# A change to a kernel

A Trainium2 kernel in raw Bass. Each change is traced through the code before it is run; then its result is given, and at the end why.

## The inputs

From the reference program:

~~~python
D_MODEL = 1024
BATCH = 1
SEQ = 256
DEPTH = 1
D_RNN = 1024
RNN_BLOCKS = 8
RNN_BLOCK_W = D_RNN // RNN_BLOCKS
CONV_W = 4
LRU_C = 8.0
N_HEADS = 8
HEAD_DIM = 128
D_ATTN = N_HEADS * HEAD_DIM
ROT_DIM = HEAD_DIM // 4
ROPE_THETA = 500000.0
DILATED_GROUPS = ((128, 1), (512, 4), (2048, 16))
NEG_INF = -1e30
IN_WIDTHS = (D_RNN, D_RNN, D_ATTN, D_ATTN, D_ATTN, D_ATTN, D_MODEL, D_MODEL)
D_IN = sum(IN_WIDTHS)
IN_SPLITS = [int(s) for s in np.cumsum(IN_WIDTHS)[:-1]]
NORM_EPS = 1e-6
DEPTH_2 = 2
PLE_DIM = 256
D_FF = 2816
EPS = 1e-6
ROPE_THETA_2 = 10000.0
RET_THETA = 10000.0
N_NORMS = 7
A_HEADS = 4
A_DK = 128
A_DV = 128
A_CHUNK = 64
B_Q_HEADS = 8
B_KV_HEADS = 2
B_HEAD_DIM = 64
B_WINDOW = 128
B_BLOCK = 128
C_HEADS = 4
C_DK = 256
C_DV = 512
C_CHUNK = 128
N_EVEN = (DEPTH_2 + 1) // 2
N_ODD = DEPTH_2 // 2
A_KW = A_HEADS * A_DK
A_VW = A_HEADS * A_DV
B_QW = B_Q_HEADS * B_HEAD_DIM
B_KW = B_KV_HEADS * B_HEAD_DIM
EVEN_IN = 2 * A_KW + 2 * A_VW + B_QW + 2 * B_KW
def setup_inputs(seed=0):
    out = dict(first_inputs(seed))
    for name, value in second_inputs(seed + 1).items():
        if name != "x":
            out[name + "_2"] = value
    return out
def setup_inputs(seed=0):
    import zlib
    import numpy as np
    out = dict(_drawn_inputs(seed))
    spreads = {}
    factors = {'g_norm': 8.0,
     'b_mod': 4.484,
     'b_gate': 27.388,
     'conv_b': 7.419,
     'b_a': 63.762,
     'b_x': 50.495,
     'hgrn_lb_2': 6.031}
    for name, (base, spread) in spreads.items():
        noise = np.random.default_rng([zlib.crc32(name.encode()), seed]).standard_normal(out[name].shape)
        drawn = base * np.exp(spread * noise) if base else spread * noise
        out[name] = __import__('jax').numpy.asarray(drawn.astype(out[name].dtype))
    for name, factor in factors.items():
        out[name] = (out[name] * factor).astype(out[name].dtype)
    return out
~~~

## The kernel

This version passes the check below. Parts that the changes do not touch are left out, as marked.

~~~python
import math
from contextlib import ExitStack
import numpy as np
import concourse.bass as bass
from concourse import mybir
from concourse.alu_op_type import AluOpType as ALU
F32 = mybir.dt.float32
F32R = mybir.dt.float32r
I32 = mybir.dt.int32
ACT = mybir.ActivationFunctionType
AX_X = mybir.AxisListType.X
P = 128
SEQ, D = 256, 1024
TOK = SEQ // P
KC = D // P
UNIT = 2048
RING = 4
BANK = 512
EPS = 1e-6
# ... lines 20 to 22 left out
CONV_W = 4
LRU_C = 8.0
FF = 2816
FF_TILES = FF // 256
FF_GROUPS = FF_TILES // 2
FF_CHUNKS = FF // P
# ... lines 29 to 31 left out
C_HEADS, C_DK, C_DV = 4, 256, 512
# ... lines 33 to 40 left out
U_EVEN_IN, U_EVEN_OUT, U_ODD_IN, U_ODD_OUT = 11, 4, 24, 8
# ... lines 42 to 46 left out
G_Q, G_K, G_XZ0, G_V, G_ZA, G_XZ1, G_GR, G_GA, G_OA, G_OR, G_WO = range(11)
SLOTS = 8 * 11
HEAD_SLOT = 38
GATE_R, GATE_I = (33, 57), (35, 59)
# ... lines 51 to 57 left out
def build(nc, io):
    with ExitStack() as ctx:
        def sem(name):
            return ctx.enter_context(nc.semaphore(name))
# ... lines 62 to 64 left out
        def sb(name, shape, dtype=F32):
            at = base[0]
            base[0] += (4 * int(np.prod(shape[1:])) + 31) // 32 * 32
            assert base[0] <= nc.sbuf_usable_end, (name, base[0], nc.sbuf_usable_end)
            return placed(name, shape, dtype, at)
# ... lines 70 to 73 left out
        xn = sb("xn", [P, TOK, D])
        feed_hi = sb("feed_hi", [P, KC, SEQ], F32R)
        feed_lo = sb("feed_lo", [P, KC, SEQ], F32R)
        g_at = base[0]
        gpre = sb("gpre", [P, D])
        gpost = sb("gpost", [P, D])
# ... lines 80 to 90 left out
        om_lb = sb("om_lb", [P, A_HEADS])
# ... lines 92 to 97 stand in the diff
        ssm = sb("ssm", [P, 4, 4])
# ... lines 99 to 125 left out
        v1 = sb("v1", [P, TOK, D])
# ... lines 127 to 152 left out
        hid_hi = sb("hid_hi", [P, FF_CHUNKS, SEQ], F32R)
        hid_lo = sb("hid_lo", [P, FF_CHUNKS, SEQ], F32R)
        sgl = sb("sgl", [P, TOK, 2, 256])
        hid = sb("hid", [P, TOK, 2, 256])
        pp = sb("pp", [P, TOK, D])
# ... lines 158 to 171 left out
        va = sb("va", [P, TOK, BANK])
        sga2 = sb("sga2", [P, TOK, A_HEADS, P])
        ymix_at = base[0]
        ymix = sb("ymix", [P, TOK, D])
# ... lines 176 to 182 left out
        vb = sb("vb", [P, TOK, P])
# ... lines 184 to 188 left out
        vc = sb("vc", [P, TOK, C_HEADS, C_DV])
# ... lines 190 to 193 left out
        acc = [ctx.enter_context(nc.psum_tensor(f"acc{t}", [P, 2 * BANK], F32)) for t in range(TOK)]
        turn = ctx.enter_context(nc.psum_tensor("turn", [P, 2, BANK], F32))
        aux = ctx.enter_context(nc.psum_tensor("aux", [P, 2, BANK], F32))
# ... lines 197 to 200 left out
        even_loaded, odd_loaded = sem("even_loaded"), sem("odd_loaded")
        pre_loaded, post_loaded = sem("pre_loaded"), sem("post_loaded")
# ... lines 203 to 212 left out
        acc_free = [sem(f"acc_free{t}") for t in range(TOK)]
        turned = [sem(f"turned{i}") for i in range(2)]
        moved = [sem(f"moved{i}") for i in range(2)]
# ... lines 216 to 221 stand in the diff
        angles_ready, lam_abs, lam_exp = sem("angles_ready"), sem("lam_abs"), sem("lam_exp")
# ... lines 223 to 235 left out
        silu_done = sem("silu_done")
        v_ready = sem("v_ready")
# ... lines 238 to 241 left out
        sq_ready, sqm_ready, rstdm_ready, silu_ready, gated = (
            sem("sq_ready"), sem("sqm_ready"), sem("rstdm_ready"), sem("silu_ready"), sem("gated"))
        ple_gate, ple_mul, ple_hi, ple_lo = sem("ple_gate"), sem("ple_mul"), sem("ple_hi"), sem("ple_lo")
        def lanes(t):
            return slice(P * t, P * t + P)
        def chunks(ap, n=4):
# ... lines 248 to 258 stand in the diff
                    n["u"] += 1
                    if u >= U_TOTAL:
                        return
                    more = 0 if it is None else it
                    act.wait_ge(loaded[u % RING], more * 16 + 16 * (raw_of(u) // RING + 1))
                    if u >= RING:
                        act.wait_ge(unit_used, more * RING + (u - RING + 1))
                    act.activation(whi[:, u % RING, :], raw[:, u % RING, :], ACT.Copy).then_inc(hi_ready, 1)
# ... lines 267 to 274 left out
            def mix():
                n["mix"] += 1
                act.wait_ge(mix_ready, n["mix"])
            def square_sum(src, junk):
# ... lines 279 to 284 stand in the diff
                act.wait_ge(turned[b], (0 if it is None else it) + (k + 1))
                return b
            def feed(dst, t, parts=2):
                for i in range(parts):
                    b = next_turn()
                    act.activation(dst[:, 4 * i:4 * i + 4, lanes(t)],
                                   turn[:, b, :].rearrange("p (c s) -> p c s", c=4), ACT.Copy).then_inc(fed_hi, 1)
            def after_h():
                n["h"] += 1
                act.wait_ge(h_ready, n["h"])
            def load_gains(dst, src, signal):
                act.dma_start(dst[:, :], src.partition_broadcast(P)).then_inc(signal, 16)
# ... lines 297 to 409 left out
            for s in range(SLOTS + 1):
# ... lines 411 to 415 left out
                if j in (5, 6, 7) or (j == 0 and s):
# ... lines 417 to 423 stand in the diff
                if j == 3 and s > 8:
# ... lines 425 to 443 left out
            feed(feed_hi, 0)
            def ffn(second, layer):
# ... lines 446 to 460 stand in the diff
                    act.dma_start(bias_b[:, :], io["bias_b"]).then_inc(even_loaded, 16)
                    act.dma_start(mask_a[:, :], io["mask_a"]).then_inc(even_loaded, 16)
                    act.dma_start(reset_a[:, :], io["reset_a"].partition_broadcast(P)).then_inc(even_loaded, 16)
                    act.dma_start(sink_b[:, :], io["sinks"].partition_broadcast(P)).then_inc(even_loaded, 16)
                    act.dma_start(onorm_a[:, :], io["onorm_a"].partition_broadcast(P)).then_inc(even_loaded, 16)
                else:
# ... lines 467 to 477 stand in the diff
                hi()
# ... lines 479 to 488 left out
                n.update(u=start["u"] + RING * loops, used=start["used"] + RING * loops,
                         first=start["first"] + loops, tb=start["tb"] + 2 * loops,
# ... lines 491 to 502 stand in the diff
                    hi()
# ... lines 504 to 562 stand in the diff
                n["tb"] += 2
# ... lines 564 to 579 stand in the diff
                act.wait_ge(b_ready, 1)
                act.activation(eb[:, :, :], ff[:, :, :], ACT.Exp).then_inc(ea_ready, 1)
                act.activation(ks[:, :, :], ff[:, :, :], ACT.Exp, scale=-1.0).then_inc(ea_ready, 1)
                act.wait_ge(ebd_in, 1)
# ... lines 584 to 591 stand in the diff
# ... lines 592 to 604 left out
                for t in range(TOK):
                    n["e"][t] += 1
                    mix()
# ... lines 608 to 630 stand in the diff
                            hi(3)
                        if which < 2:
# ... lines 633 to 639 left out
                for pair in range(2):
                    for t in range(TOK):
# ... lines 642 to 646 left out
                        act.activation(xn[:, t, C_DV:], acc[t][:, C_DV:], ACT.Square,
                                       accum_out=ssm[:, i, 1:2]).then_inc(sqm_ready, 1)
                for pair in range(2):
# ... lines 650 to 656 stand in the diff
# ... lines 657 to 662 left out
        def _(sp):
# ... lines 664 to 690 left out
            with sp.Fori(U_IN // RING + 1, U_TOTAL // RING) as it:
                for j in range(RING):
                    sp.wait_ge(lo_ready, it * RING + (j + 1 - RING))
                    sp.dma_start(raw[:, j, :], io["units"][bass.ds(it * RING + (N_MOD1 + N_MOD2 + j), 1)][0])\
                        .then_inc(loaded[j], 16)
# ... lines 696 to 708 stand in the diff
                pool.wait_ge(pool_step, n["step"])
            def rstd(times=1):
                for _ in range(times):
                    i = n["ss"] % 4
                    n["ss"] += 1
                    pool.wait_ge(ss_ready, n["ss"])
# ... lines 715 to 720 stand in the diff
                step(pool.tensor_scalar(msm[:, i, 0:heads], ssm[:, i, 0:heads], 1.0 / width, EPS,
# ... lines 722 to 728 left out
            for half in range(2):
# ... lines 730 to 732 left out
# ... lines 733 to 740 stand in the diff
                pool.tensor_tensor(sga2[:, t, :, :], sga2[:, t, :, :],
                                   onorm_a[:, :].rearrange("p (o d) -> p o d", o=1).to_broadcast([P, A_HEADS, P]),
# ... lines 743 to 752 stand in the diff
                    pool.wait_ge(acc_free[t], gates_at[TOK * pair + t])
                    part = sgc[:, t, 2 * pair:2 * pair + 2, :]
                    pool.tensor_tensor(part, part,
                                       onorm_c[:, :].rearrange("p (o d) -> p o d", o=1).to_broadcast([P, 2, C_DV]),
# ... lines 757 to 763 stand in the diff
        def _(dve):
            n = {"u": 0, "e": [0, 0], "first": 0, "used": 0, "tb": 0, "fed": 0, "rs": 0, "step": 0, "silu": 0,
                 "h": 0, "ple": 0, "post": 0, "pre": 0, "aux": 0, "att": 0}
            def mark(ins):
                n["step"] += 1
                ins.then_inc(dve_step, 1)
            def settle():
                dve.wait_ge(dve_step, n["step"])
            def lo(times=1, it=None):
                for _ in range(times):
                    u = n["u"]
                    n["u"] += 1
                    if u >= U_TOTAL:
                        return
                    dve.wait_ge(hi_ready, u + 1 if it is None else it * RING + (u + 1))
                    dve.tensor_tensor(wlo[:, u % RING, :], raw[:, u % RING, :],
                                      whi[:, u % RING, :].bitcast(F32), ALU.subtract).then_inc(lo_ready, 1)
# ... lines 781 to 802 left out
            def feed(dst, hi_part, t, parts=2):
                for i in range(parts):
                    b = next_turn()
                    n["fed"] += 1
                    dve.wait_ge(fed_hi, n["fed"])
                    part = (slice(None), slice(4 * i, 4 * i + 4), lanes(t))
                    dve.tensor_tensor(dst[part], turn[:, b, :].rearrange("p (c s) -> p c s", c=4),
                                      hi_part[part].bitcast(F32), ALU.subtract).then_inc(moved[b], 1)
            def next_rstd():
                i = n["rs"] % 4
# ... lines 813 to 838 stand in the diff
# ... lines 839 to 961 left out
            def block1_sums(g, t):
# ... lines 963 to 986 left out
                elif g == G_WO:
                    sums(t)
                    dve.wait_ge(gateb_moved, 1)
# ... lines 990 to 995 stand in the diff
                        dve.wait_ge(post_loaded, 16)
# ... lines 997 to 1074 left out
            for s in range(SLOTS + 1):
# ... lines 1076 to 1079 left out
                    block1_sums(g, 0)
# ... lines 1081 to 1087 stand in the diff
                    block1_turned(g, 0)
# ... lines 1089 to 1119 left out
            def ffn(second, layer):
                def mul(t, it=None, tiles=2, units=RING):
                    no_sums(t, units)
# ... lines 1123 to 1129 stand in the diff
                    n["fed"] += 1
                    dve.wait_ge(fed_hi, n["fed"] if it is None else it * 2 + n["fed"])
                    at = slice(4 * g, 4 * g + count) if it is None else bass.ds(it * 4 + 4 * g, 4)
                    dve.tensor_tensor(hid_lo[:, at, lanes(t)],
                                      turn[:, b, 0:P * count].rearrange("p (c s) -> p c s", c=count),
                                      hid_hi[:, at, lanes(t)].bitcast(F32), ALU.subtract).then_inc(moved[b], 1)
# ... lines 1136 to 1163 left out
                if second:
                    no_sums(0)
# ... lines 1166 to 1182 stand in the diff
                    no_sums(t)
                    n["ple"] += 1
                    dve.wait_ge(ple_gate, n["ple"])
# ... lines 1186 to 1212 stand in the diff
                no_sums(0)
# ... lines 1214 to 1326 left out
            def odd():
                feed(feed_lo, feed_hi, 1)
                def attend(a):
                    n["aux"] += 1
                    dve.wait_ge(aux_ready, n["aux"])
                    dve.tensor_tensor(att_c[:, a, :], aux[:, a % 2, 0:3 * P], decay[:, a, :], ALU.mult)\
                        .then_inc(aux_read, 1)
                for which in range(6):
                    for t in range(TOK):
                        no_sums(t)
# ... lines 1337 to 1342 stand in the diff
                        if t == 0:
                            lo(3)
# ... lines 1345 to 1354 stand in the diff
                    for t in range(TOK):
# ... lines 1356 to 1378 left out
            ffn(True, 1)
# ... lines 1380 to 1386 stand in the diff
                n["e"][t] += 1
# ... lines 1388 to 1423 left out
            def turns(parts, it=None):
                b, k = n["tb"] % 2, n["tb"] // 2
                n["tb"] += 1
                if k:
                    pe.wait_ge(moved[b], k if it is None else it + k)
                for i, part in enumerate(parts):
                    last = pe.transpose(turn[:, b, P * i:P * i + P], part, ident[:, :])
                last.then_inc(turned[b], 1)
# ... lines 1432 to 1434 left out
            def feed_rows(rows, signal=None, name=None):
                if signal is not None:
                    n[name] += 1
# ... lines 1438 to 1443 stand in the diff
                for t in range(TOK):
# ... lines 1445 to 1451 stand in the diff
                    if t == 0 and len(kinds) and hooks[2] is not None:
                        hooks[2]()
            def group_deep(count, xh, xl, chunk, first, last, hooks):
                u0 = n["u"]
                n["u"] += count
                for t in range(TOK):
                    if first:
# ... lines 1459 to 1465 stand in the diff
                    if t == 0 and hooks[2] is not None:
# ... lines 1467 to 1478 left out
            def block1_turns(g, t):
                if g in (G_Q, G_K):
                    feed_rows(xn[:, t, :], staged_dve, "dve")
                elif g in (G_XZ0, G_XZ1):
# ... lines 1483 to 1485 left out
                    pe.wait_ge(acc_free[t], g + 1)
                    turns(chunks(xn[:, t, BANK:D]))
# ... lines 1488 to 1495 stand in the diff
# ... lines 1496 to 1533 left out
            for s in range(SLOTS):
# ... lines 1535 to 1568 left out
# ... lines 1569 to 1584 stand in the diff
# ... lines 1585 to 1587 left out
                group_wide(["wide"] * 2, [lambda: hidden(FF_GROUPS - 1, 1), lambda: hidden(FF_GROUPS, 0, 2), None])
# ... lines 1589 to 1619 stand in the diff
                    pe.wait_ge(staged_act, n["act"])
                    turns(chunks(xn[:, t, 0:BANK]))
                    pe.wait_ge(acc_free[t], n["e"][t])
                    turns(chunks(xn[:, t, BANK:D]))
                def rotated(t):
                    n["dve"] += 1
                    pe.wait_ge(staged_dve, n["dve"])
                    turns(chunks(xn[:, t, 0:BANK]))
# ... lines 1628 to 1634 stand in the diff
                pe.wait_ge(keys_ready, 1)
# ... lines 1636 to 1689 left out
            def odd():
                nothing = lambda: None
                def rotated(t):
                    return lambda: feed_rows(xn[:, t, :], staged_dve, "dve")
                def attend(heads):
                    for a in heads:
                        n["aux"] += 1
                        pe.wait_ge(aux_read, n["aux"] - 2)
                        for c in range(2):
                            pe.matmul(aux[:, a % 2, 0:SEQ], kcT[:, 2 * a + c, 0:P], qcT[:, 2 * a + c, :],
                                      start=(c == 0), stop=(c == 1))
                        for c in range(2):
                            last = pe.matmul(aux[:, a % 2, SEQ:3 * P], kcT[:, 2 * a + c, P:], qcT[:, 2 * a + c, P:],
                                             start=(c == 0), stop=(c == 1))
                        last.then_inc(aux_ready, 1)
                def first_heads():
# ... lines 1706 to 1712 stand in the diff
                group_wide(["wide"] * 4, [nothing, nothing, None])
# ... lines 1714 to 1753 left out
    count = ((c - s >= 0) & (c - s <= 128)).astype(np.int64)
# ... lines 1755 to 1779 left out
    half = [slice(0, BANK), slice(BANK, D)]
# ... lines 1781 to 1783 left out
    units = [w_mod[:, 0:2 * D].reshape(-1, P, UNIT)] + [wide_units(w) for w in order] + [deep_units(w_mod[:, 2 * D:])]
# ... lines 1785 to 1789 left out
    for layer in range(2):
# ... lines 1791 to 1797 left out
    units = np.concatenate(units)
# ... lines 1799 to 1819 left out
    io = {name: nc.dram_tensor(f"in_{name}", y.shape, mybir.dt.from_np(y.dtype), kind="ExternalInput").ap()
          for name, y in arrays.items()}
# ... lines 1822 to 1825 left out
~~~

## The check

Each version is built for the chip and then run in the instruction-level simulator with its race detector on. The run must end, and the outputs must be finite and agree with the reference within bounds. A version can fail by a data race, a semaphore race, a deadlock, NaN or inf, wrong values, a read of memory that it has not written, or a refusal by the build. The simulator fills memory that was never written with NaN and refuses most reads of bytes that still belong to an earlier tile. The race detector takes semaphore waits and drains, with what follows from them, as order. Queue order serves between TensorE's matmuls and transposes, except in the row-tile case below; on another engine it does not order a compute instruction's write after an earlier compute instruction's read, whatever the distance. It also counts as data races, when nothing orders them, two engines on one PSUM bank and 32-partition quadrant, reads included; two matmuls from different row tiles of one tiling mode into one bank and quadrant; and two Pool instructions in which different Q7 cores both read or both write the same 16 partitions, the cores being counted from each operand's start partition. A wait on an engine's compute instruction covers its earlier compute instructions. Most reads of SBUF or PSUM bytes last written under another tensor's name are refused, padding included.

## Change 1, to the kernel above

~~~diff
--- before.py
+++ after.py
@@ -92,6 +92,9 @@
         pos_i = sb("pos_i", [P, 4], I32)
         pos_f = sb("pos_f", [P, 4])
         mhalf = sb("mhalf", [P, A_HEADS])
+        pre_ss = sb("pre_ss", [P, TOK])
+        pre_ms = sb("pre_ms", [P, TOK])
+        pre_rs = sb("pre_rs", [P, TOK])
         ss = sb("ss", [P, 4])
         ms = sb("ms", [P, 4])
         rs = sb("rs", [P, 4])
@@ -216,6 +219,8 @@
         fed_hi = sem("fed_hi")
         staged_act, staged_dve = sem("staged_act"), sem("staged_dve")
         ss_ready, rstd_ready = sem("ss_ready"), sem("rstd_ready")
+        pre_sums, pre_rstd = sem("pre_sums"), sem("pre_rstd")
+        normed = sem("normed")
         h_ready = sem("h_ready")
         act_step, dve_step, pool_step = sem("act_step"), sem("dve_step"), sem("pool_step")
         c_ready, first_fed = sem("c_ready"), sem("first_fed")
@@ -248,11 +253,9 @@
             return [ap[:, P * i:P * i + P] for i in range(n)]
         gates_at = []
         block = ctx.enter_context(nc.Block())
-        def n_h_updates():
-            return 2 * TOK + 2 * 4 * TOK
         @block.scalar
         def _(act):
-            n = {"u": 0, "e": [0, 0], "first": 0, "used": 0, "tb": 0, "ss": 0, "h": 0, "ple": 0, "mix": 0}
+            n = {"u": 0, "e": [0, 0], "first": 0, "used": 0, "tb": 0, "ss": 0, "h": 0, "ple": 0, "mix": 0, "pre": 0}
             def hi(times=1, it=None):
                 for _ in range(times):
                     u = n["u"]
@@ -279,6 +282,11 @@
                 i = n["ss"] % 4
                 n["ss"] += 1
                 act.activation(junk, src, ACT.Square, accum_out=ss[:, i:i + 1]).then_inc(ss_ready, 1)
+            def pre_square(t, junk):
+                act.activation(junk, h[:, t, :], ACT.Square, accum_out=pre_ss[:, t:t + 1]).then_inc(pre_sums, 1)
+            def pre_scale(t):
+                n["pre"] += 1
+                act.wait_ge(pre_rstd, n["pre"])
             def next_turn(it=None):
                 b, k = n["tb"] % 2, n["tb"] // 2
                 n["tb"] += 1
@@ -417,7 +425,7 @@
                     hi()
                 if (s == 8 * G_WO + 5) or s == SLOTS:
                     after_h()
-                    square_sum(h[:, 0 if s < SLOTS else 1, :], xn[:, 0 if s < SLOTS else 1, :])
+                    pre_square(0 if s < SLOTS else 1, v1[:, 0 if s < SLOTS else 1, :])
                 if s == 8 * G_WO:
                     load_gains(gpre, io["norm_g"][0, 0:1, :], pre_loaded)
                     load_gains(gpost, io["g_final"], post_loaded)
@@ -446,15 +454,13 @@
                 def silu(t, it=None):
                     sums(t, it=it)
                     act.activation(sgl[:, t, :, :], acc[t][:, :].rearrange("p (i n) -> p i n", i=2)[:, :, 0:256],
-                                   ACT.Silu).then_inc(silu_done, 1)
+                                   ACT.Silu, scale=pre_rs[:, t:t + 1]).then_inc(silu_done, 1)
                 def hidden(g, t, count=4, it=None):
                     b = next_turn(it)
                     dst = hid_hi[:, 4 * g:4 * g + count, lanes(t)] if it is None else \
                         hid_hi[:, bass.ds(it * 4 + 4 * g, 4), lanes(t)]
                     act.activation(dst, turn[:, b, 0:P * count].rearrange("p (c s) -> p c s", c=count),
                                    ACT.Copy).then_inc(fed_hi, 1)
-                load_gains(gpost, io["norm_g"][layer, 5:6, :] if second else io["norm_g"][layer, 1:2, :],
-                           post_loaded)
                 if second:
                     act.dma_start(pT[:, :, :], io["pT"][layer]).then_inc(ple_loaded, 16)
                 elif layer == 0:
@@ -467,11 +473,15 @@
                     act.dma_start(decay[:, :, :], io["decay"]).then_inc(odd_loaded, 16)
                     act.dma_start(onorm_c[:, :], io["onorm_c"].partition_broadcast(P)).then_inc(odd_loaded, 16)
                 feed(feed_hi, 1)
+                load_gains(gpost, io["norm_g"][layer, 5:6, :] if second else io["norm_g"][layer, 1:2, :],
+                           post_loaded)
                 if not second:
                     load_gains(gpre, io["norm_g"][layer, 2:3, :], pre_loaded)
                 else:
                     act.wait_ge(ple_loaded, 16 * (layer + 1))
                     act.activation(pT_hi[:, :, :], pT[:, :, :], ACT.Copy).then_inc(ple_hi, 1)
+                for t in range(TOK):
+                    pre_scale(t)
                 silu(0)
                 hi(3)
                 hidden(0, 0)
@@ -491,12 +501,12 @@
                          e=[k + loops for k in start["e"]])
                 hidden(FF_GROUPS - 1, 1)
                 sums(0)
-                act.activation(sgl[:, 0, 0, :], acc[0][:, 0:256], ACT.Silu).then_inc(silu_done, 1)
+                act.activation(sgl[:, 0, 0, :], acc[0][:, 0:256], ACT.Silu, scale=pre_rs[:, 0:1]).then_inc(silu_done, 1)
                 hi()
                 hidden(FF_GROUPS, 0, 2)
                 hi()
                 sums(1, units=2)
-                act.activation(sgl[:, 1, 0, :], acc[1][:, 0:256], ACT.Silu).then_inc(silu_done, 1)
+                act.activation(sgl[:, 1, 0, :], acc[1][:, 0:256], ACT.Silu, scale=pre_rs[:, 1:2]).then_inc(silu_done, 1)
                 if second:
                     sums(0)
                     act.activation(pp[:, 0, :], acc[0][:, :], ACT.Copy).then_inc(acc_free[0], 1)
@@ -504,59 +514,60 @@
                     sums(1, units=1)
                     act.activation(pp[:, 1, :], acc[1][:, :], ACT.Copy).then_inc(acc_free[1], 1)
                 hidden(FF_GROUPS, 1, 2)
-                hi(2 * RING)
+                hi(2 * RING - 1)
                 for t in range(TOK):
                     sums(t, units=U_FFN_OUT)
                     square_sum(acc[t][:, :], xn[:, t, :])
                     if t == 0:
                         hi()
-                    after_h()
+                        feed(feed_hi, 0)
                     if not second:
-                        square_sum(h[:, t, :], xn[:, t, :])
+                        after_h()
+                        pre_square(t, sgl[:, :, :, :].rearrange("p t i n -> p (t i n)"))
                     if t == 0:
-                        hi(2)
-                        feed(feed_hi, 0)
+                        hi(3)
             def embedding(layer):
+                feed(feed_hi, 1)
                 load_gains(gpost, io["norm_g"][layer, 6:7, :], post_loaded)
                 if not layer:
                     load_gains(gpre, io["norm_g"][1, 0:1, :], pre_loaded)
-                feed(feed_hi, 1)
                 for t in range(TOK):
                     sums(t)
                     act.activation(xn[:, t, :], acc[t][:, :], ACT.Sigmoid).then_inc(ple_gate, 1)
-                    if t == 0:
-                        hi()
                     n["ple"] += 1
                     act.wait_ge(ple_mul, n["ple"])
                     square_sum(xn[:, t, :], acc[t][:, :])
                     if t == 0:
-                        hi()
-                    after_h()
-                    if not layer:
-                        square_sum(h[:, t, :], xn[:, t, :])
-                    if t == 0:
                         hi(2)
                         if not layer:
                             feed(feed_hi, 0)
-            def mixer_end(units):
+                    if not layer:
+                        after_h()
+                        pre_square(t, sgl[:, :, :, :].rearrange("p t i n -> p (t i n)"))
+                    if t == 0:
+                        hi(2)
+            def mixer_end(units, junk):
                 for t in range(TOK):
                     sums(t, units)
                     square_sum(acc[t][:, :], xn[:, t, :])
                     if t == 0:
                         hi()
+                        feed(feed_hi, 0)
                     after_h()
-                    square_sum(h[:, t, :], xn[:, t, :])
+                    pre_square(t, junk[t])
                     if t == 0:
                         hi(3)
-                        feed(feed_hi, 0)
             def even():
+                feed(feed_hi, 1)
                 load_gains(gpost, io["norm_g"][0, 3:4, :], post_loaded)
-                feed(feed_hi, 1)
                 load_gains(gpre, io["norm_g"][0, 4:5, :], pre_loaded)
                 for t in range(TOK):
+                    pre_scale(t)
                     sums(t)
-                    act.activation(xn[:, t, 0:BANK], acc[t][:, 0:BANK], ACT.Copy).then_inc(staged_act, 1)
-                    act.activation(xn[:, t, BANK:D], acc[t][:, BANK:D], ACT.Silu).then_inc(acc_free[t], 1)
+                    act.activation(xn[:, t, 0:BANK], acc[t][:, 0:BANK], ACT.Identity,
+                                   scale=pre_rs[:, t:t + 1]).then_inc(staged_act, 1)
+                    act.activation(xn[:, t, BANK:D], acc[t][:, BANK:D], ACT.Silu,
+                                   scale=pre_rs[:, t:t + 1]).then_inc(acc_free[t], 1)
                     if t == 0:
                         hi(RING)
                         n["tb"] += 2
@@ -564,16 +575,19 @@
                 for t in range(TOK):
                     sums(t)
                     act.activation(sga2[:, t, :, :], acc[t][:, BANK:D].rearrange("p (a d) -> p a d", a=A_HEADS),
-                                   ACT.Silu).then_inc(silu_ready, 1)
-                    act.activation(va[:, t, :], acc[t][:, 0:BANK], ACT.Copy).then_inc(acc_free[t], 1)
+                                   ACT.Silu, scale=pre_rs[:, t:t + 1]).then_inc(silu_ready, 1)
+                    act.activation(va[:, t, :], acc[t][:, 0:BANK], ACT.Identity, scale=pre_rs[:, t:t + 1])\
+                        .then_inc(acc_free[t], 1)
                     if t == 0:
                         hi(RING)
                 act.wait_ge(moved[0], n["tb"] // 2)
                 act.wait_ge(moved[1], n["tb"] // 2)
                 act.activation(fT[:, :, :], fT[:, :, :], ACT.Sigmoid).then_inc(f_sig, 1)
                 sums(0)
-                act.activation(vb[:, 0, :], acc[0][:, BANK + P:BANK + 2 * P], ACT.Copy).then_inc(v_ready, 1)
-                act.activation(xn[:, 0, 0:BANK + P], acc[0][:, 0:BANK + P], ACT.Copy).then_inc(acc_free[0], 1)
+                act.activation(vb[:, 0, :], acc[0][:, BANK + P:BANK + 2 * P], ACT.Identity,
+                               scale=pre_rs[:, 0:1]).then_inc(v_ready, 1)
+                act.activation(xn[:, 0, 0:BANK + P], acc[0][:, 0:BANK + P], ACT.Identity,
+                               scale=pre_rs[:, 0:1]).then_inc(acc_free[0], 1)
                 act.wait_ge(f_ready, 1)
                 act.activation(fT[:, :, :], ff[:, :, :], ACT.Ln).then_inc(logs_ready, 1)
                 hi(2)
@@ -584,8 +598,10 @@
                 act.activation(ebd[:, :, :], ebd[:, :, :], ACT.Exp).then_inc(ea_ready, 1)
                 hi()
                 sums(1, units=3)
-                act.activation(vb[:, 1, :], acc[1][:, BANK + P:BANK + 2 * P], ACT.Copy).then_inc(v_ready, 1)
-                act.activation(xn[:, 1, 0:BANK + P], acc[1][:, 0:BANK + P], ACT.Copy).then_inc(acc_free[1], 1)
+                act.activation(vb[:, 1, :], acc[1][:, BANK + P:BANK + 2 * P], ACT.Identity,
+                               scale=pre_rs[:, 1:2]).then_inc(v_ready, 1)
+                act.activation(xn[:, 1, 0:BANK + P], acc[1][:, 0:BANK + P], ACT.Identity,
+                               scale=pre_rs[:, 1:2]).then_inc(acc_free[1], 1)
                 for t in range(TOK):
                     n["tb"] += 2
                 for i in range(B_HEADS + 1):
@@ -608,23 +624,28 @@
                     act.activation(xn[:, t, 0:BANK], acc[t][:, 0:BANK], ACT.Square).then_inc(sq_ready, 1)
                 for t in range(TOK):
                     feed(feed_hi, t)
-                mixer_end(U_EVEN_OUT)
+                mixer_end(U_EVEN_OUT, [ymix[:, t, :] for t in range(TOK)])
             def odd():
+                feed(feed_hi, 1)
                 load_gains(gpost, io["norm_g"][1, 3:4, :], post_loaded)
-                feed(feed_hi, 1)
                 load_gains(gpre, io["norm_g"][1, 4:5, :], pre_loaded)
                 for which in range(6):
                     for t in range(TOK):
+                        if which == 0:
+                            pre_scale(t)
                         sums(t)
                         if which < 2:
-                            act.activation(xn[:, t, :], acc[t][:, :], ACT.Copy).then_inc(acc_free[t], 1)
+                            act.activation(xn[:, t, :], acc[t][:, :], ACT.Identity, scale=pre_rs[:, t:t + 1])\
+                                .then_inc(acc_free[t], 1)
                         elif which < 4:
                             act.activation(vc[:, t, 2 * which - 4:2 * which - 2, :],
-                                           acc[t][:, :].rearrange("p (a d) -> p a d", a=2), ACT.Copy)\
+                                           acc[t][:, :].rearrange("p (a d) -> p a d", a=2), ACT.Identity,
+                                           scale=pre_rs[:, t:t + 1])\
                                 .then_inc(acc_free[t], 1)
                         else:
                             act.activation(sgc[:, t, 2 * which - 8:2 * which - 6, :],
-                                           acc[t][:, :].rearrange("p (a d) -> p a d", a=2), ACT.Silu)\
+                                           acc[t][:, :].rearrange("p (a d) -> p a d", a=2), ACT.Silu,
+                                           scale=pre_rs[:, t:t + 1])\
                                 .then_inc(acc_free[t], 1)
                             gates_at.append(n["e"][t])
                         if t == 0:
@@ -650,7 +671,7 @@
                     for t in range(TOK):
                         feed(feed_hi if pair == 0 else feed2_hi, t)
                 hi(RING)
-                mixer_end(U_ODD_OUT)
+                mixer_end(U_ODD_OUT, [vc[:, t, 0:2, :].rearrange("p a d -> p (a d)") for t in range(TOK)])
             ffn(False, 0)
             even()
             ffn(True, 0)
@@ -696,13 +717,14 @@
             for u in range(U_TOTAL // RING * RING, U_TOTAL):
                 sp.wait_ge(lo_ready, u + 1 - RING)
                 sp.dma_start(raw[:, u % RING, :], io["units"][raw_of(u)]).then_inc(loaded[u % RING], 16)
+            stages = 1 + 2 * 4
             for t in range(TOK):
-                sp.wait_ge(h_ready, n_h_updates() - 1 + t)
+                sp.wait_ge(normed, 2 * (TOK * (stages - 1) + t + 1))
                 sp.dma_start(io["out"][lanes(t), :], h[:, t, :]).then_inc(stored, 16)
             sp.wait_ge(stored, 16 * TOK)
         @block.gpsimd
         def _(pool):
-            n = {"step": 0, "ss": 0, "ssm": 0}
+            n = {"step": 0, "ss": 0, "ssm": 0, "pre": 0}
             def step(ins):
                 n["step"] += 1
                 ins.then_inc(pool_step, 1)
@@ -715,6 +737,16 @@
                     step(pool.tensor_scalar(ms[:, i:i + 1], ss[:, i:i + 1], 1.0 / D, EPS, ALU.mult, ALU.add))
                     pool.tensor_tensor(rs[:, i:i + 1], ms[:, i:i + 1], mhalf[:, 0:1], ALU.pow)\
                         .then_inc(rstd_ready, 1)
+            def rstd_pre(t):
+                n["pre"] += 1
+                pool.wait_ge(pre_sums, n["pre"])
+                step(pool.tensor_scalar(pre_ms[:, t:t + 1], pre_ss[:, t:t + 1], 1.0 / D, EPS, ALU.mult, ALU.add))
+                pool.tensor_tensor(pre_rs[:, t:t + 1], pre_ms[:, t:t + 1], mhalf[:, 0:1], ALU.pow)\
+                    .then_inc(pre_rstd, 1)
+            def norms():
+                for t in range(TOK):
+                    rstd()
+                    rstd_pre(t)
             def rstd_heads(i, heads, width):
                 n["ssm"] += 1
                 pool.wait_ge(sqm_ready, n["ssm"])
@@ -733,8 +765,8 @@
                 pool.tensor_tensor(rg[:, :, :], rg[:, :, :],
                                    not0[:, :].rearrange("p (o s) -> p o s", o=1).to_broadcast([P, 4, SEQ]),
                                    ALU.mult).then_inc(kept_decay, 1)
-            rstd(4)
-            rstd(4)
+            norms()
+            norms()
             pool.wait_ge(even_loaded, 16 * 5)
             for t in range(TOK):
                 pool.wait_ge(silu_ready, t + 1)
@@ -743,10 +775,10 @@
                                    ALU.mult).then_inc(gated, 1)
             for t in range(TOK):
                 rstd_heads(t, A_HEADS, P)
-            rstd(4)
+            norms()
             rstd(2)
-            rstd(4)
-            rstd(4)
+            norms()
+            norms()
             pool.wait_ge(odd_loaded, 16 * 2)
             for pair in range(2):
                 for t in range(TOK):
@@ -757,7 +789,7 @@
                                        ALU.mult).then_inc(gated, 1)
             for i in range(2 * TOK):
                 rstd_heads(i, 2, C_DV)
-            rstd(4)
+            norms()
             rstd(2)
             rstd(2)
         @block.vector
@@ -813,26 +845,36 @@
                 n["rs"] += 1
                 dve.wait_ge(rstd_ready, n["rs"])
                 return rs[:, i:i + 1]
-            def pre(t):
-                r = next_rstd()
-                if t == 0:
+            halves = [slice(0, BANK), slice(BANK, D)]
+            def pre(t, half):
+                if t == 0 and half == 0:
                     n["pre"] += 1
                     dve.wait_ge(pre_loaded, 16 * n["pre"])
-                dve.scalar_tensor_tensor(xn[:, t, :], h[:, t, :], r, gpre[:, :], ALU.mult, ALU.mult)\
-                    .then_inc(staged_dve, 1)
-            def post(t, src, factor=None):
-                r = next_rstd()
+                dve.tensor_tensor(xn[:, t, halves[half]], h[:, t, halves[half]], gpre[:, halves[half]], ALU.mult)\
+                    .then_inc(normed, 1)
+            def scale_out(t, src, dst, factor=1.0):
                 if t == 0:
                     n["post"] += 1
                     dve.wait_ge(post_loaded, 16 * n["post"])
-                dve.scalar_tensor_tensor(xn[:, t, :], src, r, gpost[:, :], ALU.mult, ALU.mult)\
-                    .then_inc(acc_free[t], 1)
+                dve.wait_ge(ss_ready, n["rs"] + 1)
+                dve.scalar_tensor_tensor(dst, src, factor, gpost[:, :], ALU.mult, ALU.mult).then_inc(acc_free[t], 1)
                 dve.wait_ge(acc_free[t], n["e"][t])
-                if factor is None:
-                    dve.tensor_tensor(h[:, t, :], h[:, t, :], xn[:, t, :], ALU.add).then_inc(h_ready, 1)
-                else:
-                    dve.scalar_tensor_tensor(h[:, t, :], xn[:, t, :], factor, h[:, t, :], ALU.mult, ALU.add)\
-                        .then_inc(h_ready, 1)
+            def add_out(t, out, next_norm):
+                r = next_rstd()
+                for half in range(2):
+                    ins = dve.scalar_tensor_tensor(h[:, t, halves[half]], out[:, halves[half]], r, h[:, t, halves[half]],
+                                                   ALU.mult, ALU.add)
+                    if not next_norm:
+                        ins.then_inc(normed, 1)
+                    else:
+                        if half == 0:
+                            mark(ins)
+                            settle()
+                        else:
+                            ins.then_inc(h_ready, 1)
+                            n["h"] += 1
+                            dve.wait_ge(h_ready, n["h"])
+                        pre(t, half)
             def rotate(t, heads, half, table, a, b, width):
                 x = xn[:, t, 0:heads * width].rearrange("p (a d) -> p a d", a=heads)[:, :, 0:2 * half]\
                     .rearrange("p a (i f) -> p a i f", i=2)
@@ -990,6 +1032,7 @@
                     dve.tensor_tensor(xn[:, t, :], acc[t][:, :], gate_b[:, :], ALU.mult).then_inc(acc_free[t], 1)
                     dve.wait_ge(acc_free[t], n["e"][t])
                     dve.tensor_tensor(h[:, t, :], h[:, t, :], xn[:, t, :], ALU.add).then_inc(h_ready, 1)
+                    n["h"] += 2
                     r = next_rstd()
                     if t == 0:
                         n["post"] += 1
@@ -1081,7 +1124,9 @@
                 if j in (5, 6, 7) or (j == 0 and s):
                     lo()
                 if s == 8 * G_WO + 5 or s == SLOTS:
-                    pre(0 if s < SLOTS else 1)
+                    dve.wait_ge(h_ready, n["h"])
+                    for half in range(2):
+                        pre(0 if s < SLOTS else 1, half)
                 if j == 3 and s > 8:
                     block1_turned(g - 1, 1)
                 if j == 7 and g < G_WO:
@@ -1123,7 +1168,8 @@
                     n["silu"] += 1
                     dve.wait_ge(silu_done, n["silu"] if it is None else it * 2 + n["silu"])
                     up = acc[t][:, :].rearrange("p (i n) -> p i n", i=2)[:, 0:tiles, 256:512]
-                    dve.tensor_tensor(hid[:, t, 0:tiles, :], up, sgl[:, t, 0:tiles, :], ALU.mult)\
+                    dve.scalar_tensor_tensor(hid[:, t, 0:tiles, :], up, pre_rs[:, t:t + 1], sgl[:, t, 0:tiles, :],
+                                             ALU.mult, ALU.mult)\
                         .then_inc(acc_free[t], 1)
                 def hidden(g, t, count=4, it=None):
                     b = next_turn(it)
@@ -1166,17 +1212,14 @@
                     lo()
                     no_sums(1, 1)
                 hidden(FF_GROUPS, 1, 2)
-                lo(2 * RING)
+                lo(2 * RING - 1)
                 for t in range(TOK):
                     sums(t, U_FFN_OUT)
-                    post(t, acc[t][:, :], 0.5)
+                    scale_out(t, acc[t][:, :], xn[:, t, :], 0.5)
+                    add_out(t, xn[:, t, :], not second)
                     if t == 0:
-                        lo()
-                    if not second:
-                        pre(t)
-                    if t == 0:
-                        lo(2)
                         feed(feed_lo, feed_hi, 0)
+                        lo(RING)
             def embedding(layer):
                 feed(feed_lo, feed_hi, 1)
                 for t in range(TOK):
@@ -1186,27 +1229,21 @@
                     for e in range(TOK):
                         dve.wait_ge(acc_free[e], n["e"][e] - (1 if e <= t else 0))
                     dve.tensor_tensor(xn[:, t, :], xn[:, t, :], pp[:, t, :], ALU.mult).then_inc(ple_mul, 1)
+                    scale_out(t, xn[:, t, :], pp[:, t, :])
+                    add_out(t, pp[:, t, :], not layer)
                     if t == 0:
                         lo()
-                    post(t, xn[:, t, :])
-                    if t == 0:
-                        lo()
-                    if not layer:
-                        pre(t)
-                    if t == 0:
-                        lo(2)
                         if not layer:
                             feed(feed_lo, feed_hi, 0)
+                        lo(3)
             def mixer_end(units):
                 for t in range(TOK):
                     sums(t, units)
-                    post(t, acc[t][:, :])
+                    scale_out(t, acc[t][:, :], xn[:, t, :])
+                    add_out(t, xn[:, t, :], True)
                     if t == 0:
-                        lo()
-                    pre(t)
-                    if t == 0:
-                        lo(3)
                         feed(feed_lo, feed_hi, 0)
+                        lo(RING)
             def even():
                 feed(feed_lo, feed_hi, 1)
                 mark(dve.memset(att_a[:, :, :], 0.0))
@@ -1337,6 +1374,10 @@
                         if which < 2:
                             dve.wait_ge(acc_free[t], n["e"][t])
                             rotate(t, C_HEADS, FREQC, ROPEC, ropec_a, ropec_b, C_DK)
+                        if which == 3 and t == 0:
+                            dve.wait_ge(odd_loaded, 16 * 2)
+                            attend(0)
+                            attend(1)
                         if which == 3 and t == 1:
                             attend(2)
                             attend(3)
@@ -1345,10 +1386,6 @@
                         if which < 2:
                             take((qcT if which == 0 else kcT)[:, 0:4, lanes(t)])
                             n["tb"] += 1
-                        if which == 3 and t == 0:
-                            dve.wait_ge(odd_loaded, 16 * 2)
-                            attend(0)
-                            attend(1)
                         if t == 0:
                             lo()
                 for pair in range(2):
@@ -1380,7 +1417,7 @@
             embedding(1)
         @block.tensor
         def _(pe):
-            n = {"u": 0, "e": [0, 0], "tb": 0, "h": 0, "dve": 0, "act": 0, "aux": 0, "ple": 0}
+            n = {"u": 0, "e": [0, 0], "tb": 0, "h": 0, "dve": 0, "act": 0, "aux": 0, "normed": 0}
             def ready(t, it=None):
                 if n["e"][t]:
                     pe.wait_ge(acc_free[t], n["e"][t] if it is None else it + n["e"][t])
@@ -1438,6 +1475,13 @@
                     pe.wait_ge(signal, n[name])
                 turns(chunks(rows[:, 0:BANK]))
                 turns(chunks(rows[:, BANK:D]))
+            def feed_normed(rows):
+                for half in (rows[:, 0:BANK], rows[:, BANK:D]):
+                    n["normed"] += 1
+                    pe.wait_ge(normed, n["normed"])
+                    turns(chunks(half))
+            def hooked(count, i):
+                return i == (count - 2 if count == RING else count - 1)
             def group_wide(kinds, hooks, it=None):
                 u0 = n["u"]
                 n["u"] += len(kinds)
@@ -1445,7 +1489,7 @@
                     ready(t, it)
                     for i, kind in enumerate(kinds):
                         unit(u0 + i, t, it)
-                        if i == len(kinds) - 1:
+                        if hooked(len(kinds), i):
                             hooks[t]()
                         ins = wide(u0 + i, i, t) if kind == "wide" else narrow(u0 + i, t)
                         ends(ins, t, i == len(kinds) - 1)
@@ -1459,7 +1503,7 @@
                         ready(t)
                     for i in range(count):
                         unit(u0 + i, t)
-                        if i == count - 1 and hooks[t] is not None:
+                        if hooked(count, i) and hooks[t] is not None:
                             hooks[t]()
                         ins = deep(u0 + i, i, t, xh, xl, chunk + 2 * i, first and i == 0, last and i == count - 1)
                         ends(ins, t, last and i == count - 1)
@@ -1488,8 +1532,10 @@
                 elif g == G_GA:
                     pe.wait_ge(mixed_read, HEADS)
                     feed_rows(yat[:, t, :])
-                elif g in (G_OR, G_WO):
+                elif g == G_OR:
                     feed_rows(xn[:, t, :], staged_dve, "dve")
+                elif g == G_WO:
+                    feed_normed(xn[:, t, :])
             def gates(half, which):
                 pe.wait_ge(block1_loaded, 16 * 4)
                 pe.wait_ge(conv_done, half + 1)
@@ -1569,16 +1615,12 @@
                 ins = wide(u, i, t) if g <= G_GA else deep(u, i, t, feed_hi, feed_lo, 2 * i, i == 0, i == 3)
                 ends(ins, t, i == 3)
             n["u"] = RING * (G_WO + 1)
-            def wait_h():
-                n["h"] += 1
-                pe.wait_ge(h_ready, n["h"])
-            n["h"] = 2 * TOK
             def ffn(second, layer):
                 def hidden(g, t, count=4, it=None):
                     pe.wait_ge(acc_free[t], n["e"][t] if it is None else it + n["e"][t])
                     turns([hid[:, t, c // 2, P * (c % 2):P * (c % 2) + P] for c in range(count)], it)
                 all_moved()
-                group_wide(["wide"] * 4, [lambda: feed_rows(xn[:, 1, :], staged_dve, "dve"), lambda: hidden(0, 0),
+                group_wide(["wide"] * 4, [lambda: feed_normed(xn[:, 1, :]), lambda: hidden(0, 0),
                                           all_moved])
                 loops = FF_GROUPS - 1
                 start = {k: list(v) if k == "e" else v for k, v in n.items()}
@@ -1589,31 +1631,19 @@
                 if second:
                     pe.wait_ge(ple_lo, layer + 1)
                     group_deep(1, pT_hi, pT_lo, 0, True, True, [None, None, None])
-                group_deep(4, hid_hi, hid_lo, 0, True, False, [lambda: hidden(FF_GROUPS, 1, 2), None, None])
-                group_deep(4, hid_hi, hid_lo, 8, False, False, [None, None, None])
+                group_deep(3, hid_hi, hid_lo, 0, True, False, [lambda: hidden(FF_GROUPS, 1, 2), None, None])
+                group_deep(4, hid_hi, hid_lo, 6, False, False, [None, None, None])
                 all_moved()
-                if second:
-                    def rows():
-                        wait_h()
-                        feed_rows(h[:, 0, :])
-                else:
-                    def rows():
-                        feed_rows(xn[:, 0, :], staged_dve, "dve")
-                        n["h"] += TOK
-                group_deep(3, hid_hi, hid_lo, 16, False, True, [None, rows, None])
+                rows = h if second else xn
+                group_deep(4, hid_hi, hid_lo, 14, False, True, [None, lambda: feed_normed(rows[:, 0, :]), None])
             def embedding(layer):
-                def second_rows():
-                    wait_h()
-                    feed_rows(h[:, 1, :])
                 def next_rows():
                     if not layer:
-                        feed_rows(xn[:, 0, :], staged_dve, "dve")
-                        n["h"] += TOK
+                        feed_normed(xn[:, 0, :])
                 all_moved()
-                group_deep(4, feed_hi, feed_lo, 0, True, True, [second_rows, next_rows, all_moved])
+                group_deep(4, feed_hi, feed_lo, 0, True, True, [lambda: feed_normed(h[:, 1, :]), next_rows, all_moved])
             def normed_rows():
-                feed_rows(xn[:, 0, :], staged_dve, "dve")
-                n["h"] += TOK
+                feed_normed(xn[:, 0, :])
             def even():
                 def staged(t):
                     n["act"] += 1
@@ -1628,7 +1658,7 @@
                     turns([xn[:, t, BANK:BANK + P]])
                 nothing = lambda: None
                 all_moved()
-                group_wide(["wide"] * 4, [lambda: feed_rows(xn[:, 1, :], staged_dve, "dve"), lambda: staged(0),
+                group_wide(["wide"] * 4, [lambda: feed_normed(xn[:, 1, :]), lambda: staged(0),
                                           all_moved])
                 group_wide(["wide"] * 4, [lambda: staged(1), nothing, None])
                 group_wide(["wide", "wide", "narrow"], [nothing, lambda: rotated(0), None])
@@ -1706,7 +1736,7 @@
                     all_moved()
                     attend((0, 1))
                 all_moved()
-                group_wide(["wide"] * 4, [rotated(1), rotated(0), all_moved])
+                group_wide(["wide"] * 4, [lambda: feed_normed(xn[:, 1, :]), rotated(0), all_moved])
                 group_wide(["wide"] * 4, [rotated(1), rotated(0), None])
                 group_wide(["wide"] * 4, [rotated(1), nothing, None])
                 group_wide(["wide"] * 4, [first_heads, lambda: attend((2, 3)), None])
~~~

### Trace

1. The diff, hunk by hunk.
 - SBUF: `pre_ss`, `pre_ms`, `pre_rs`, each [P, 2].
 - Semaphores: `pre_sums`, `pre_rstd`, `normed`.
 - ACT: `pre_square`, `pre_scale`; junk moves to `v1`, `sgl`, `ymix`, `vc`; evacuations gain `scale=pre_rs`; gain loads move behind `feed(feed_hi, 1)`; `hi` and `feed` calls are regrouped.
 - SP: the final wait is on `normed`.
 - Pool: `norms()` replaces `rstd(4)`.
 - DVE: `pre` by halves, `scale_out`, `add_out`; `mul` takes `pre_rs`; `lo` regrouped; odd `attend(0)`, `attend(1)` earlier.
 - PE: `feed_normed`, `hooked`, and FFN-out groups of 3, 4, 4.

2. Are the new statistics written before use, and are old values safe? `pre_square` writes `pre_ss[:, t]` and raises `pre_sums`. Pool waits for it, writes `pre_ms` through `step`, then `pre_rs`, and raises `pre_rstd`. ACT waits in `pre_scale` before any `scale=pre_rs`. DVE's `mul` waits on `silu_done`, raised by ACT instructions behind `pre_scale`. The next write of `pre_rs[:, 0]` waits for a `pre_sums` that follows `after_h`, hence follows DVE's last read and ACT's own earlier reads. `pre_ss` is rewritten only after ACT has waited on `pre_rstd`. All three names are ordered both ways.

3. Do the `ss` counts stay aligned? One mixer stage used to make four `ss_ready` increments (two output sums, two pre sums). Now it makes two, and pool's `norms()` takes rstd, pre 0, rstd, pre 1, which is ACT's order. The second FFN and `embedding(1)` have no pre sum and keep `rstd(2)`. `embedding(0)` has `norms()`. DVE takes one `next_rstd` per `add_out`, as does block 1's printed line. The counts agree.

4. Count `h_ready`. Block 1 gives two per t, and `n["h"] += 2` records that: 2 at slot 8*G_WO+5, 4 at SLOTS. Later only `next_norm` stages raise it, and ACT calls `after_h` only under `not second`, under `not layer`, or in `mixer_end`. The conditions match those of DVE.

5. Count `normed`. Block 1's `pre` gives 4; each of eight stages gives 4, from `pre` or from the plain final update. The total is 36. SP waits for 2*(16+1) = 34 at t = 0 and 36 at t = 1, where each row of `h` is complete. PE consumes rows in order: 1, 2 at G_WO row 0, 3, 4 in the FFN's first group, then pairs per stage. PE has taken 32 after `embedding(1)`'s `h[:, 1, :]`. `staged_dve` loses these increments on both sides.

6. Does `add_out` race with itself? `scale_out` writes `xn` (or `pp`), raises `acc_free[t]` and waits for it. Half 0 of `h` is marked and settled, then `pre(t, 0)` overwrites `xn[:, t, 0:512]`, whose reader was that settled add. Half 1 waits on `h_ready`. In `embedding`, `scale_out` reads `xn` and writes `pp`; `ss_ready` at `n["rs"] + 1` covers ACT's square, which itself waited on `ple_mul`. That wait also keeps DVE off `acc[t]` until ACT's PSUM access is over; the Trainium skill counts two engines on one bank and quadrant as a collision, reads included.

7. Can a gain load overwrite a row still in use? The load of `gpost` now follows `feed(feed_hi, 1)`. That waits on `turned` for row 1, whose transposes waited on `normed`, raised after `scale_out` on row 1. The same chain covers `gpre`'s last read at half 1. Had the loads stayed ahead of the feed, nothing would cover this; moved, they are ordered.

8. Is the junk safe? `sgl` is 2*2*256 = 1024 elements, and `vc[:, t, 0:2, :]` is 2*512. Their PE or DVE readers finished before `sums` or `after_h`. Two successive `sgl` junk writes are separated: pool takes `pre_sums` for t = 0 before the `rstd` of t = 1, on which the second `h_ready` depends. For `v1` the readers precede the G_WO sums on PE. Whether a table such as `bias_b` lies over `v1` is in left-out lines; its DMA follows on ACT's queue without a new wait.

9. Does the earlier hook deadlock? With count 4 it runs before the matmul of i = 2, after `unit`. In `mixer_end` ACT does `hi()` before `feed(feed_hi, 0)`: it needs unit 0 used at t = 1, and i = 0 is past by then. In `embedding` `hi(2)` needs units 0 and 1, also past. DVE feeds before `lo(RING)`, and ACT's `hi(3)` follows its feed, so DVE's `hi_ready` waits are met.

10. FFN-out units: 3 + 4 + 4 = 11, chunks starting at 0, 6, 14, ending at 21. ACT does 7 + 1 + 3 = 11 and DVE 7 + 4 = 11. The seventh of `hi(7)` prepares unit 10, needing unit 6 used, the last of the second group. `hi()` then needs unit 7, before the hook at i = 2 of the third group. No cycle.

11. FFN start: ACT does `silu(0)`, `hi(3)`, `hidden(0, 0)`. `hi(3)` needs units 0 to 2 used at t = 1. PE's hook at i = 2 waits only for `mul(0)` and moved turn buffers, then issues that matmul. This closes.

12. Odd group 3: `attend((2, 3))` at t = 1, i = 2 waits for `aux_read`. If DVE stood in `lo(3)` first, it would need unit 2, which is behind that hook: a cycle. The diff puts `attend(0)`, `attend(1)` before `lo(3)`, and `first_heads` runs at t = 0 with units already split. `lo(3)` then finds unit 2 coming.

13. Values: the row factor commutes with the matmul, and every FFN, even and odd evacuation carries it once; SwiGLU carries it on both gate and up. `embedding` reads plain `h`, and `pT` is unscaled. The 0.5 moved into `scale_out`. The results agree to rounding.

14. Weighing: no certain fault is found. The riskiest new access is PE's half-row read and DVE's overwrite of `xn`, closed by `normed` and by `settle()`; the unseen placement of `v1` and the left-out hooks remain as residual risk. The forecast is a pass.

Verdict before the run: it passes the check (chance of passing: 79 in 100).

### Result

The version passed the check.

## Why change 1 passed

A near version deadlocked:

~~~text
DeadlockException: Deadlock detected!
simulate(): machine quiescent with 54 timeline(s) still parked — deadlock:
  core 0 I-1248: parked on SemWait { wait: SyncWait { sync_type: semaphore, id: 115, ant_name: Some("unit_used"), wait_mode: sem_ge_imm, wait_value: Some(178), wait_reg: None }, receive_overhead_ns: 8 }
  core 0 I-1793: parked on SemWait { wait: SyncWait { sync_type: semaphore, id: 121, ant_name: Some("acc_free0"), wait_mode: sem_ge_imm, wait_value: Some(44), wait_reg: None }, receive_overhead_ns: 35 }
[cut]
~~~

From that version to this one:

~~~diff
--- before.py
+++ after.py
@@ -1375,4 +1375,8 @@
                             dve.wait_ge(acc_free[t], n["e"][t])
                             rotate(t, C_HEADS, FREQC, ROPEC, ropec_a, ropec_b, C_DK)
+                        if which == 3 and t == 0:
+                            dve.wait_ge(odd_loaded, 16 * 2)
+                            attend(0)
+                            attend(1)
                         if which == 3 and t == 1:
                             attend(2)
@@ -1383,8 +1387,4 @@
                             take((qcT if which == 0 else kcT)[:, 0:4, lanes(t)])
                             n["tb"] += 1
-                        if which == 3 and t == 0:
-                            dve.wait_ge(odd_loaded, 16 * 2)
-                            attend(0)
-                            attend(1)
                         if t == 0:
                             lo()
~~~

The easiest place to break is the fourth wide group in `odd()`. `hooked` now runs a four-unit group's hook before the matmul of `i = 2`, so at `t = 1` PE waits in `attend((2, 3))` on `aux_read` with the group's third unit not yet used up. `aux_read` rises only when DVE runs `attend(0)` and `attend(1)`. In this version DVE runs them, behind `dve.wait_ge(odd_loaded, 16 * 2)`, before `lo(3)`, so PE goes on.

In the near version they stood after `lo(3)`. The third `lo` waits for ACT's `hi_ready`, and ACT's `act.wait_ge(unit_used, more * RING + (u - RING + 1))` waits for PE to finish that unit.

The counts match the message. Units before `odd()` are 44 + 33 + 15 + 34 + 4 + 33 = 163, so the fourth group holds 175 to 178 and its third unit is 177. `unit_used` 178 is therefore the wait of u = 181. The `acc_free0` 44 wait is likely Pool waiting for the first gate evacuation, behind the same stop; the message does not name the engine. The rule, that a cycle of waits never ends, comes from the code and the message.

On a chip. No chip run of this version is shown, and a pass in the simulator leaves that open.

The trace in hindsight. The forecast was right. Step 12 decided it: it names the cycle through `lo(3)`, unit 2 and `aux_read`, and the moved `attend` lines that break it; the near run confirms it. One false step: step 7 says "nothing would cover this" of loads kept ahead of the feed. After an `add_out` stage with a next norm, row 1's `after_h()` already follows `scale_out`'s read of `gpost`; among the `add_out` stages only those without it, and row 1's `gpre` read at half 1, lack that cover. Steps 3 to 5 and 10 recount correctly: 36 `normed` increments, waits at 34 and 36, 32 consumed, 11 units. Step 8's `v1` and step 11's DVE order rested on left-out lines; the pass settles those doubts for the simulator.

To carry over. When a hook that waits on another engine moves ahead of a matmul, list which weight units that engine must split before it answers. None of them may need the buffer that the held matmul has yet to release.
